# A change to a kernel

A Trainium2 kernel in Tile. Each change is traced through the code before it is run; then its result is given, and at the end why.

## The inputs

From the reference program:

~~~python
D_MODEL = 1024
BATCH = 1
SEQ = 2048
DEPTH = 1
DEC_BATCH = 8
DEC_SEQ = 8
PAST_LEN = 2048
PAGE_SIZE = 128
ATTN_WIDTH = D_MODEL // 2
POOL_WIDTH = D_MODEL - ATTN_WIDTH
HEAD_DIM = 64
N_HEADS = ATTN_WIDTH // HEAD_DIM
N_KV_HEADS = 2
GROUP = N_HEADS // N_KV_HEADS
WINDOW = 128
BLOCK = 128
ROPE_THETA = 10000.0
POOL_WINDOWS = (2, 4, 8, 16)
N_POOL_GROUPS = len(POOL_WINDOWS)
POOL_CG = POOL_WIDTH // N_POOL_GROUPS
POOL_BUF = max(POOL_WINDOWS) - 1
D_FF = 4 * D_MODEL
PLE_DIM = 256
EPS = 1e-6
Q_COLS = N_HEADS * HEAD_DIM
KV_COLS = N_KV_HEADS * HEAD_DIM
IN_COLS = Q_COLS + 2 * KV_COLS + POOL_WIDTH
NEG = -1e30
kernel_name = "hymba_pool_swa_sink_decoder_step"
_drawn_inputs = setup_inputs
def setup_inputs(seed: int = 0) -> dict:
    key = jax.random.key(seed)
    ks = jax.random.split(key, 24)
    f32 = jnp.float32
    nrm = lambda k, s: jax.random.normal(k, s, f32)
    gain = lambda k, n: 1.0 + 0.1 * nrm(k, (DEPTH, n))
    return {
        "x_prompt": nrm(ks[0], (BATCH, SEQ, D_MODEL)),
        "x_sample": nrm(ks[1], (DEC_BATCH, DEC_SEQ, D_MODEL)),
        "state_k": nrm(ks[2], (DEPTH, DEC_BATCH, WINDOW, N_KV_HEADS, HEAD_DIM)),
        "state_v": nrm(ks[3], (DEPTH, DEC_BATCH, WINDOW, N_KV_HEADS, HEAD_DIM)),
        "state_pool": nrm(ks[4], (DEPTH, DEC_BATCH, POOL_BUF, POOL_WIDTH)),
        "p_prompt": nrm(ks[5], (DEPTH, BATCH, SEQ, PLE_DIM)),
        "p_sample": nrm(ks[6], (DEPTH, DEC_BATCH, DEC_SEQ, PLE_DIM)),
        "w_in": nrm(ks[7], (DEPTH, D_MODEL, IN_COLS)) * D_MODEL ** -0.5,
        "attn_sinks": 0.5 * nrm(ks[8], (DEPTH, N_HEADS)),
        "pool_w": nrm(ks[9], (DEPTH, N_POOL_GROUPS, POOL_CG, POOL_CG)) * POOL_CG ** -0.5,
        "pool_scale": gain(ks[10], POOL_WIDTH),
        "g_attn_out": gain(ks[11], ATTN_WIDTH),
        "g_pool_out": gain(ks[12], POOL_WIDTH),
        "w_out": nrm(ks[13], (DEPTH, ATTN_WIDTH + POOL_WIDTH, D_MODEL)) * (ATTN_WIDTH + POOL_WIDTH) ** -0.5,
        "g_pre_mix": gain(ks[14], D_MODEL),
        "g_post_mix": gain(ks[15], D_MODEL),
        "g_pre_mlp": gain(ks[16], D_MODEL),
        "g_post_mlp": gain(ks[17], D_MODEL),
        "w_up": nrm(ks[18], (DEPTH, D_MODEL, D_FF)) * D_MODEL ** -0.5,
        "w_down": nrm(ks[19], (DEPTH, D_FF, D_MODEL)) * D_FF ** -0.5,
        "w_ple": nrm(ks[20], (DEPTH, PLE_DIM, D_MODEL)) * PLE_DIM ** -0.5,
        "w_ple_gate": nrm(ks[21], (DEPTH, D_MODEL, D_MODEL)) * D_MODEL ** -0.5,
        "b_ple_gate": 0.01 * nrm(ks[22], (DEPTH, D_MODEL)),
    }
def setup_inputs(seed=0):
    import zlib
    import numpy as np
    out = dict(_drawn_inputs(seed))
    spreads = {}
    factors = {'attn_sinks': 8.0, 'b_ple_gate': 57.55}
    for name, (base, spread) in spreads.items():
        noise = np.random.default_rng([zlib.crc32(name.encode()), seed]).standard_normal(out[name].shape)
        drawn = base * np.exp(spread * noise) if base else spread * noise
        out[name] = __import__('jax').numpy.asarray(drawn.astype(out[name].dtype))
    for name, factor in factors.items():
        out[name] = (out[name] * factor).astype(out[name].dtype)
    return out
~~~

## The kernel

This version passes the check below. Parts that the changes do not touch are left out, as marked.

~~~python
# ... lines 1 to 5 stand in the diff
from concourse import mybir
from concourse._compat import with_exitstack
F32 = mybir.dt.float32
F32R = mybir.dt.float32r
BF16 = mybir.dt.bfloat16
AF = mybir.ActivationFunctionType
ALU = mybir.AluOpType
PSUM = bass.MemoryType.PSUM
P = 128
D = 1024
SEQ = 2048
NDEC = 8
TDEC = 8
NS = NDEC * TDEC
PAST = 2048
WIN = 128
HD = 64
NH = 8
DFF = 4096
# ... lines 25 to 28 left out
NT = SEQ // P
# ... lines 30 to 33 left out
C_ICNT = C_SMASK + 2 * 192
C_HOT = C_ICNT + 64
C_COLS = C_HOT + 4
ORDER = "f f f f l f a f f p a f f f f f a f p f a f f l a a p"
ORDERW = "e a e f f l f f f f p a f f f e f a f f p a f f f f p a a l"
ORDER1 = "f a f f f l a f f f p f a f f f f f p l f a a a p"
# ... lines 40 to 45 stand in the diff
    c = np.zeros((P, C_COLS), np.float32)
    p = np.arange(P)[:, None]
    j = np.arange(256)[None, :]
    c[:, C_MASK : C_MASK + 256] = np.where((j > p) & (j <= p + P), 0.0, NEG)
    b4, t = p // 32, p % 8
    for q in range(2):
        o = C_SMASK + q * 192
        js = np.arange(P)[None, :]
        c[:, o : o + P] = np.where(js > t, 0.0, NEG)
        jn = np.arange(NS)[None, :]
        ok = (jn // TDEC == q * 4 + b4) & (jn % TDEC <= t)
        c[:, o + P : o + 192] = np.where(ok, 0.0, NEG)
    for g, w in enumerate(POOL_W):
# ... lines 59 to 70 left out
def trunk(ctx: ExitStack, tc: tile.TileContext, i: dict, o: dict):
    nc = tc.nc
    V, A, G, T, SY = nc.vector, nc.scalar, nc.gpsimd, nc.tensor, nc.sync
# ... lines 74 to 76 left out
    p_t = i["p_t"].rearrange("(k p) t -> p k t", p=P)
    w_in, w_out, w_up, w_down = (i[n][0] for n in ("w_in", "w_out", "w_up", "w_down"))
    w_ple, w_gate = i["w_ple"][0], i["w_ple_gate"][0]
    yp = o["y_prompt"][0]
    ys = o["y_sample"].rearrange("b t d -> (b t) d")
    def xrows(t):
        return xs if t < 0 else xp[t * P : (t + 1) * P]
    cp = ctx.enter_context(tc.tile_pool(name="cp", bufs=1))
    dp = ctx.enter_context(tc.tile_pool(name="dp", bufs=1, space=bass.MemoryType.DRAM))
    ident = cp.tile([P, P], F32, name="ident")
    G.memset(ident, 0.0)
    G.affine_select(out=ident, in_=ident, compare_op=ALU.not_equal, fill=1.0, base=0, pattern=[[-1, P]], channel_multiplier=1)
# ... lines 89 to 99 left out
    def queue(out, in_):
        tc.keep_in_program_order(SY.dma_start(out, in_))
    def lo_of(out, full, hi, eng=V):
        eng.tensor_tensor(out=out, in0=full, in1=hi.bitcast(F32), op=ALU.subtract)
    def mm3(ps, lhs, rhs, first, last):
        T.matmul(ps, lhs[0], rhs[0], start=first, stop=False)
        T.matmul(ps, lhs[0], rhs[1], start=False, stop=False)
        T.matmul(ps, lhs[1], rhs[0], start=False, stop=last)
    def rstd_of(pool, ss, n, dim, cols=1):
        r = pool.tile([P, cols], F32, tag="rst", bufs=6, name="rst")
        G.tensor_scalar(out=r[:n], in0=ss, scalar1=1.0 / dim, scalar2=EPS, op0=ALU.mult, op1=ALU.add)
        q = pool.tile([P, cols], F32, tag="rsq", bufs=6, name="rsq")
        G.tensor_tensor(out=q[:n], in0=r[:n], in1=mhalf[:n].to_broadcast([n, cols]) if cols > 1 else mhalf[:n], op=ALU.pow)
        return q
    def pool(stack, name, bufs=1, **k):
        return stack.enter_context(tc.tile_pool(name=name, bufs=bufs, reuse_waits="tile", **k))
    def halves(x):
        return x[:, 0:4], x[:, 4:8]
    class Ring:
        def __init__(self, stack, name, k, **how):
            self.name, self.n, self.stack, self.how = name, 0, stack, how
            self.slots = []
            self.more(k)
        def more(self, k, stack=None):
            for _ in range(k):
                self.slots.append(pool(stack or self.stack, f"{self.name}{len(self.slots)}", **self.how))
# ... lines 126 to 130 left out
        def tile(self, shape, dt, slot=None, **k):
            p = slot or self.slots[self.n % len(self.slots)]
            self.n += slot is None
            return p.tile(shape, dt, tag=self.name, bufs=1, name=self.name, **k)
# ... lines 135 to 138 left out
    def sumsq(few, src, n, junk):
        ss = few.tile([P, 1], F32, tag="ss", bufs=3, name="ss")
        A.activation(out=junk[:n], in_=src, func=AF.Square, accum_out=ss[:n])
        return rstd_of(few, ss[:n], n, D)
    def fold(into, ps, tag="y", bufs=2, rows=512):
        s = into.tile([P, 512], F32, tag=tag, bufs=bufs, name="fold", padded_shape=[P, rows])
        V.tensor_copy(s[:NS], ps[NS:])
        V.tensor_tensor(out=ps[:NS], in0=ps[:NS], in1=s[:NS], op=ALU.add)
    def mmt(t, ps, a, w, first, last, more=False):
# ... lines 148 to 150 left out
        both = (ps, a, w[0])
# ... lines 152 to 156 left out
    def split_into(dst, src, copy, eng=V):
        copy(out=dst[:, 0], in_=src)
        lo_of(dst[:, 1], src, dst[:, 0], eng)
    class Mixed:
        def __init__(self, stack):
            self.wo = [pool(stack, f"wo{k}") for k in range(8)]
            self.msp, self.mrp = pool(stack, "msp"), pool(stack, "mrp")
            self.early = pool(stack, "early")
            self.w, self.m, self.z = {}, {}, {}
# ... lines 166 to 179 left out
        def product(self, t, nh, bank, into=None):
# ... lines 181 to 183 left out
            pab = [bank.tile([P, 512], F32, tag="acc", name="pab") for _ in range(2)]
# ... lines 185 to 211 left out
    with ExitStack() as sa:
        sw = sa.enter_context(ExitStack())
        wp = sw.enter_context(tc.tile_pool(name="wp", bufs=1, reuse_waits="tile"))
        fp = sw.enter_context(tc.tile_pool(name="fp", bufs=2, reuse_waits="tile"))
        ca = sa.enter_context(tc.tile_pool(name="ca", bufs=1, side="right", reuse_waits="tile"))
        pa = sa.enter_context(tc.tile_pool(name="pa", bufs=2, side="right", reuse_waits="tile"))
        scp = sa.enter_context(tc.tile_pool(name="scp", bufs=2, space=PSUM))
        tr = sa.enter_context(tc.tile_pool(name="tr", bufs=2, space=PSUM))
# ... lines 220 to 223 left out
            ps = tr.tile([P, 4, P], F32, tag="tr", name="spin")
# ... lines 225 to 243 left out
        pw = ca.tile([P, 2, 4, P], F32R, name="pw")
        def load_w_in(k, part):
            c0, cw = (0, 768) if part == 0 else (768, 512)
            raw = over.pool.tile([P, cw], F32, tag="raw", bufs=9, name="raw", padded_shape=[P, 768])
# ... lines 248 to 253 left out
            raw, sc = (over.pool.tile([P, 512], F32, tag="raw", bufs=9, name="raw", padded_shape=[P, 768]) for _ in range(2))
# ... lines 255 to 270 left out
            xt = fp.tile([P, 8, P], F32, tag="xt", bufs=2, name="xt")
# ... lines 272 to 288 left out
            cs = fp.tile([P, 128], F32, tag="cs", bufs=2, name="cs")
            r0 = SEQ if t < 0 else t * P
            queue(cs[:n], i["rope"][r0 : r0 + n])
            junk = fp.tile([P, D], BF16, tag="junk", bufs=1, name="junk")
# ... lines 293 to 371 left out
                    ps = tr.tile([P, 4, P], F32R, tag="tr", name="trk")
# ... lines 373 to 383 left out
                        ps = tr.tile([P, 4, P], F32R, tag="tr", name="trq")
# ... lines 385 to 400 left out
                    d = dp.tile([NS, c], F32, name="fresh")
# ... lines 402 to 410 left out
                pr = over.pool.tile([P, 4, 256], F32, tag="pr", bufs=2, name="pr")
# ... lines 412 to 452 left out
            part = over.pool.tile([P, 4, P], F32, tag="part", bufs=1, name="part")
# ... lines 454 to 457 left out
                    ps = tr.tile([P, 4, P], F32, tag="tr", name="trp")
                    for hh in range(4):
                        T.transpose(ps[:, hh, :], pr[:, hh, kb * P : (kb + 1) * P], ident)
                    pt = over.pool.tile([P, 2, 4, P], F32R, tag="pt", bufs=3, name="pt")
# ... lines 462 to 487 left out
            ps = tr.tile([P, 4, P], F32, tag="tr", name="tru")
# ... lines 489 to 560 left out
            ps = tr.tile([P, 512], F32, tag="tr", name="trq")
# ... lines 562 to 616 left out
                pt = tr.tile([P, 2, 2, P], F32, tag="tr", name="trps")
# ... lines 618 to 634 left out
        over_s = tc.tile_pool(name="over_s", bufs=1, side="right", reuse_waits="tile")
# ... lines 636 to 679 left out
        last = iter(())
        for t in range(-1, NT):
# ... lines 682 to 690 left out
            if t < 0:
# ... lines 692 to 696 left out
                over.pool = sa.enter_context(tc.tile_pool(name="over_p", bufs=1, side="right", reuse_waits="tile"))
                run(f)
            else:
                e = split_w_out((t - 3) % 4, (t - 3) // 4) if 3 <= t < 11 else iter(())
                if t == NT - 1:
                    sw.close()
                    s2 = ctx.enter_context(ExitStack())
                    mixed = Mixed(s2)
                    bank = sw.enter_context(tc.tile_pool(name="first", bufs=2, space=PSUM, reuse_waits="tile"))
                    e = mixed.first(bank)
                order = {NT - 2: ORDER1, NT - 1: ORDER2}.get(t, ORDERW if 3 <= t < 11 else ORDER)
                weave(order, a=attention(t, kp, qT, mix, sq), p=p, f=f, l=last, e=e)
                last = finish(t, mix, sq)
        run(last)
        sw.close()
    with ExitStack() as sb:
        acc = pool(sb, "acc", 6, space=PSUM)
        trb = pool(sb, "trb", 2, space=PSUM)
        def pairs_of(tp):
            return (2 * tp, 2 * tp + 1) if tp >= 0 else (-1,)
        def wid(tp):
            return P if tp >= 0 else NS // 2
        def pieces(tp):
            at = tp * P if tp >= 0 else NT // 2 * P
            end, out = at + wid(tp), []
            c = at
            while c < end:
                n = min(end, (c // UP_N + 1) * UP_N) - c
                out.append((c // UP_N, c % UP_N, c - at, n))
                c += n
            return out
        N_BLOCKS = (SEQ + NS) // 2 // UP_N
        A11, A12, A22, S1, S2, S3, S4 = range(7)
        hfd = [dp.tile([P, 7, 4, UP_N], F32, name=f"hfd{b}") for b in range(N_BLOCKS)]
# ... lines 731 to 736 stand in the diff
            eng.tensor_tensor(out=s[:, 2], in0=a11, in1=a21, op=ALU.subtract)
            eng.tensor_tensor(out=s[:, 3], in0=a12, in1=s[:, 1], op=ALU.subtract)
        s2r = sb.enter_context(ExitStack())
        with s2:
            p2 = pool(s2r, "p2", side="right")
            gpost, gmlp = rows_of(p2, "g_post_mix"), rows_of(p2, "g_pre_mlp")
            def mix_out(t, nh):
                if t not in mixed.z:
                    mixed.z[t] = p2.tile([P, D], F32, tag="z", bufs=2, name="z")
                    mixed.load(t)
                for _ in mixed.product(t, nh, acc, p2):
                    pass
            added = {}
            def first_residual(t):
                n = tn(t)
                z = mixed.z[t]
                xt = p2.tile([P, D], F32, tag="xt", bufs=2, name="xt")
                SY.dma_start(xt[:n], xrows(t))
                rs = sumsq(p2, z[:n], n, p2.tile([P, D], BF16, tag="junk", bufs=1, name="junk"))
# ... lines 756 to 758 left out
                rs = sumsq(p2, xt[:n], n, z)
# ... lines 760 to 765 left out
                    ps = trb.tile([P, 4, P], F32, tag="tr", name="trx")
# ... lines 767 to 810 left out
        def products(rounds):
            last = []
            for quads in rounds:
# ... lines 814 to 824 left out
                last = quads
            for q in last:
                q.end()
        with ExitStack() as s3:
# ... lines 829 to 844 left out
            def load_ops(b, ks=OPS):
                o7 = {}
                for k in ks:
                    f = sp3.tile([P, 4, UP_N], F32)
                    SY.dma_start(f, hfd[b][:, k])
                    o7[k] = ops[PLACES[b][OPS.index(k)]].tile([P, 2, 4, UP_N], F32R)
                    split_into(o7[k], f, A.copy)
                return o7
            def space():
                operands(NT // 2 - 1, *late_h)
                s2r.close()
# ... lines 856 to 861 stand in the diff
                def rows(dst, r, c):
                    c0 = j * 256 + c * P
                    SY.dma_start(dst, w_up[r * 512 : (r + 1) * 512, c0 : c0 + P].rearrange("(k p) f -> p k f", p=P))
                def put(src):
                    g = g3.tile([P, 2, 4, P], F32R)
                    split_into(g, src, A.copy)
                    return g
                def diff(t, x, y):
                    V.tensor_tensor(out=t, in0=x, in1=y, op=ALU.subtract)
                rows(b11, 0, 0)
                if b == 0:
                    rows(t3, 0, 1)
# ... lines 874 to 886 left out
            class UpQuad:
                def __init__(self, b, j, o7, w):
                    self.b, self.j, self.o7, self.w = b, j, o7, w
                def begin(self):
                    self.r = p3.tile([P, 2, 2, UP_N], F32, tag="r", bufs=2, name="r")
                    if self.ahead:
                        self.ahead()
                def bank(self):
                    return acc.tile([P, 512], F32, tag="acc", name="up")[:, :UP_N]
                def product(self, ps, op, k, fresh):
                    a, w = self.o7[op], self.w[k]
                    for c in range(4):
                        l = (w[:, 0, c], w[:, 1, c])
                        r = (a[:, 0, c], a[:, 1, c])
                        st = fresh and c == 0
                        T.matmul(ps, l[0], r[0], start=st, stop=False, skip_group_check=not fresh)
                        T.matmul(ps, l[0], r[1], start=False, stop=False, skip_group_check=not fresh)
                        T.matmul(ps, l[1], r[0], start=False, stop=c == 3, skip_group_check=not fresh)
                def snap(self, ps):
                    s = p3.tile([P, UP_N], F32, tag="snap", bufs=4, name="snap")
                    with tc.high_priority():
                        A.copy(out=s, in_=ps)
                    return s
                def out(self, ps, s, h, c):
                    t = p3.tile([P, UP_N], F32, tag="t", bufs=2, name="t")
                    with tc.high_priority():
                        V.tensor_tensor(out=t, in0=ps, in1=s, op=ALU.add)
                        V.scalar_tensor_tensor(out=self.r[:, c, h], in0=t, scalar=0.0, in1=t, op0=ALU.max, op1=ALU.mult)
                def p1(self):
                    self.x = self.bank()
                    self.product(self.x, A11, 0, True)
                    self.s1 = self.snap(self.x)
                def p2(self):
                    y = self.bank()
                    self.product(y, A12, 1, True)
                    self.out(y, self.s1, 0, 0)
                def p6(self):
                    self.product(self.x, S2, 2, False)
                    self.s2 = self.snap(self.x)
                def p7(self):
                    self.z = self.bank()
                    self.product(self.z, S3, 3, True)
                def p5(self):
                    self.product(self.x, S1, 4, False)
                    self.out(self.z, self.snap(self.x), 1, 1)
                def end(self):
# ... lines 933 to 940 left out
                    for tp in range(-1, NT // 2):
                        for blk, off, c0, n in pieces(tp):
                            if blk == self.b:
                                dst = ffd[tp][:, 2 * self.j : 2 * self.j + 2, :, c0 : c0 + n].rearrange("p c h n -> p (c h) n")
                                SY.dma_start(dst, r[:, :, off : off + n])
            def up_rounds():
                todo = [(b, j) for b in range(N_BLOCKS) for j in range(DFF // 256)]
# ... lines 948 to 951 left out
                def begin(k):
                    if k < len(rounds):
                        coming[k] = up_weights(*todo[k])
                        next(coming[k])
# ... lines 956 to 963 left out
                sp3.slots.append(sp_late.slots[0])
                sp3.n = 1
                o7s[0].update(load_ops(0, OPS[5:]))
# ... lines 967 to 969 left out
                behind = {
                    0: {"p6": late_first, "p5": lambda: residual_late(1)},
                    1: {"p6": turn_late, "p5": turn_late},
                    2: {"p2": space},
                }
                for k, r in enumerate(rounds):
# ... lines 976 to 981 stand in the diff
                        q.ahead, q.then = None, {}
                    quads[-1].ahead = ahead
                    quads[-1].then = behind.get(k, {})
                    yield quads
# ... lines 986 to 992 stand in the diff
        raws.how = {}
        raws.more(1)
        turned8 = Ring(sb, "ms", 3)
        def wtile(src):
# ... lines 997 to 1035 stand in the diff
                def quarter(k, c):
                    rows = w_down[g * 512 : (g + 1) * 512, c * 512 : (c + 1) * 512].rearrange("(j k p) f -> k p j f", k=2, p=P)
                    q = raws.tile([P, 2, 512], F32)
                    load = SY.dma_start(q, rows[k])
                    if g > 0:
                        tc.keep_in_program_order(load)
                    return q
                def diff(t, x, y):
                    tc.keep_in_program_order(G.tensor_tensor(out=t, in0=x, in1=y, op=ALU.subtract))
                    return t
                b11, b21 = quarter(0, 0), quarter(1, 0)
                yield wtile(b11)
                yield wtile(b21)
                b12, b22 = quarter(0, 1), quarter(1, 1)
                t1 = diff(b11, b12, b11)
                t2 = diff(raws.tile([P, 2, 512], F32), b22, t1)
# ... lines 1052 to 1073 left out
            class DownQuad:
                def __init__(self, g, tp, o7, w):
                    self.g, self.tp, self.o7, self.w = g, tp, o7, w
                def begin(self):
                    if self.ahead:
                        self.ahead()
                def bank(self):
                    return acc.tile([P, 512], F32, tag="acc", name="dn")
                def product(self, ps, op, k, fresh):
                    m, c0, step = self.o7[op]
                    w = self.w[k]
                    for j in range(2):
                        l = (m[:, 0, c0 + step * j], m[:, 1, c0 + step * j])
                        r = (w[:, 0, j], w[:, 1, j])
                        T.matmul(ps, l[0], r[0], start=fresh and j == 0, stop=False, skip_group_check=not fresh)
                        T.matmul(ps, l[0], r[1], start=False, stop=False, skip_group_check=not fresh)
                        T.matmul(ps, l[1], r[0], start=False, stop=j == 1, skip_group_check=not fresh)
                def add(self, ps, h, c, first=False):
# ... lines 1092 to 1097 left out
                def p1(self):
                    self.x = self.bank()
                    self.product(self.x, A11, 0, True)
                    self.add(self.x, 0, 0, True)
                def p2(self):
                    y = self.bank()
                    self.product(y, A12, 1, True)
                    self.add(y, 0, 0)
                def p6(self):
                    self.product(self.x, S2, 2, False)
                    self.add(self.x, 1, 0, True)
                def p7(self):
                    self.z = self.bank()
                    self.product(self.z, S3, 3, True)
                def p5(self):
                    self.product(self.x, S1, 4, False)
                    self.add(self.x, 1, 1, True)
                    self.add(self.z, 1, 1)
                def end(self):
                    self.product(self.x, S4, 5, False)
# ... lines 1118 to 1123 stand in the diff
                m = few.tile([P, 4, P], F32R, tag="mss", bufs=1, name="mss")
                A.copy(out=m[:, :, :NS], in_=fr)
                lo_of(m[:, :, NS:], fr, m[:, :, :NS])
                return m
            def sample_down(g, w, m):
                def add(ps, c, first):
                    z = zs[-1][:, c * 512 : (c + 1) * 512]
                    with tc.high_priority():
                        if first and g == 0:
                            A.copy(out=z, in_=ps)
                        else:
                            V.tensor_tensor(out=z, in0=ps, in1=z, op=ALU.add)
                def product(ps, odd, wk, first, last, more=False):
                    for j in range(2):
                        mmt(-1, ps, m[:, 2 * j + odd], (wk[:, 0, j], wk[:, 1, j]), first and j == 0, last and j == 1, more)
                x, y = (acc.tile([P, 512], F32, tag="acc", name="dn") for _ in range(2))
# ... lines 1140 to 1146 left out
            def fold_sample():
                z = zs[-1]
                for c in range(2):
                    ns = slice(c * 512, c * 512 + 512)
                    s = few.tile([P, 512], F32, tag="mss", bufs=1, name="fold")
                    V.tensor_copy(s[:NS], z[NS:, ns])
                    V.tensor_tensor(out=z[:NS, ns], in0=z[:NS, ns], in1=s[:NS], op=ALU.add)
            def down_quads():
                n_groups, n_pairs = DFF // 512, NT // 2
                todo = [(g, tp) for g in range(n_groups) for tp in range(n_pairs)]
                ws = {0: list(down_weights(0))}
                held, coming = {0: ff_operands(0, 0)}, {}
                def quad(k):
                    g, tp = todo[k]
                    q = DownQuad(g, tp, held.pop(k), ws[g])
                    def ahead():
# ... lines 1163 to 1165 left out
                        if g == 1 and tp == 7:
                            queue(o["new_k_sample"][0, :, : WIN - TDEC], i["state_k"][0, :, TDEC:])
                            queue(o["new_v_sample"][0, :, : WIN - TDEC], i["state_v"][0, :, TDEC:])
                            queue(o["new_pool_sample"][0, :, : HALO - TDEC], i["state_pool"][0, :, TDEC:])
                        if tp == 0:
                            coming[-1] = sample_operands(g)
                        if tp == 2:
                            sample_down(g, ws[g], coming[-1])
                        if g + 1 < n_groups:
                            if tp >= 2:
                                w = ws.setdefault(g + 1, [])
                                w += islice(coming.setdefault(g + 1, down_weights(g + 1)), 2 if tp == 7 else 1)
                        else:
# ... lines 1179 to 1188 stand in the diff
                for k in range(n - 2):
                    q = quad(k)
                    if k == n - 3:
                        q.then = {"p2": lambda: held.update({n - 1: ff_operands(*todo[n - 1])})}
# ... lines 1193 to 1258 stand in the diff
    ("new_k_prompt", (1, 1, WIN, 2, HD)),
    ("new_v_prompt", (1, 1, WIN, 2, HD)),
    ("new_pool_prompt", (1, 1, HALO, 512)),
    ("new_k_sample", (1, NDEC, WIN, 2, HD)),
    ("new_v_sample", (1, NDEC, WIN, 2, HD)),
    ("new_pool_sample", (1, NDEC, HALO, 512)),
]
_INS = [
    "x_prompt", "x_sample", "state_k", "state_v", "state_pool", "p_prompt", "p_sample", "w_in", "attn_sinks", "pool_w",
    "pool_scale", "g_attn_out", "g_pool_out", "w_out", "g_pre_mix", "g_post_mix", "g_pre_mlp", "g_post_mlp", "w_up",
    "w_down", "w_ple", "w_ple_gate", "b_ple_gate",
# ... lines 1270 to 1297 left out
~~~

## The check

Each version is built for the chip and then run in the instruction-level simulator with its race detector on. The run must end, and the outputs must be finite and agree with the reference within bounds. A version can fail by a data race, a semaphore race, a deadlock, NaN or inf, wrong values, a read of memory that it has not written, or a refusal by the build. The simulator fills memory that was never written with NaN and refuses most reads of bytes that still belong to an earlier tile. Tile gives a tile its slot at its first write; tiles of one tag take their slots in the order in which the code first writes them, while other ready work may be reordered; a deadlock over slots is found when the kernel is built. The race detector takes semaphore waits and drains, with what follows from them, as order. Queue order serves between TensorE's matmuls and transposes, except in the row-tile case below; on another engine it does not order a compute instruction's write after an earlier compute instruction's read, whatever the distance. It also counts as data races, when nothing orders them, two engines on one PSUM bank and 32-partition quadrant, reads included; two matmuls from different row tiles of one tiling mode into one bank and quadrant; and two Pool instructions in which different Q7 cores both read or both write the same 16 partitions, the cores being counted from each operand's start partition. A wait on an engine's compute instruction covers its earlier compute instructions. Most reads of SBUF or PSUM bytes last written under another tensor's name are refused, padding included.

## Change 1, to the kernel above

~~~diff
--- before.py
+++ after.py
@@ -1,5 +1,5 @@
 from contextlib import ExitStack, nullcontext
-from itertools import islice, zip_longest
+from itertools import cycle, islice, zip_longest
 import numpy as np
 import concourse.bass as bass
 import concourse.tile as tile
@@ -40,6 +40,8 @@
 ORDER2 = "e a p l a a e l a p e a e p e e"
 ORDER0 = "f a f a a p a a p a a f f f a f p f"
 UP_N = 352
+SPILLED = (1, 2, 3, 4, 5)
+GATE_ORDER = (0, 6, 7, 1, 2, 3, 4, 5)
 def tn(t):
     return NS if t < 0 else P
 def constant_table():
@@ -731,6 +733,9 @@
         ffd = {tp: dp.tile([P, DFF // P, 2, wid(tp)], F32, name=f"ffd{tp + 1}") for tp in range(-1, NT // 2)}
         upt = [dp.tile([P, 4, 4, P], F32, name=f"upt{j}") for j in range(DFF // 256)]
         x1d = {t: dp.tile([P, D], F32, name=f"x1d{t + 1}") for t in range(-1, NT)}
+        gwd = [[dp.tile([P, 2, 2, 512], F32, name=f"gwd{k}{u}") for u in range(2)] for k in range(7)]
+        pld = {tp: [dp.tile([P, 2, 512], F32, name=f"pld{tp + 1}{k}") for k in range(2)] for tp in range(-1, NT // 2)}
+        zd = {tp: dp.tile([P, 2, D], F32, name=f"zd{tp}") for tp in SPILLED}
         def a_sums(eng, s, a11, a12, a21, a22):
             eng.tensor_tensor(out=s[:, 0], in0=a21, in1=a22, op=ALU.add)
             eng.tensor_tensor(out=s[:, 1], in0=s[:, 0], in1=a11, op=ALU.subtract)
@@ -856,6 +861,73 @@
                 for n in ("x0", "x1"):
                     ops[n] = Ring(s3, n, 1)
                 g3.first(3)
+            def gate_sums(st):
+                gw = pool(st, "gw")
+                for c in range(4):
+                    raw = gw.tile([P, 7, 512], F32, tag="raw", bufs=1, name="graw")
+                    b11, b21, t2, t3, t1, b22, t4 = (raw[:, k] for k in range(7))
+                    for dst, r, h in ((b11, 0, 0), (t3, 0, 1), (b22, 1, 1), (b21, 1, 0)):
+                        SY.dma_start(dst, w_gate[r * 512 + c * P : r * 512 + c * P + P, h * 512 : h * 512 + 512])
+                    yield
+                    for t, x, y in ((t1, t3, b11), (t2, b22, t1), (t3, b22, t3), (t4, b21, t2)):
+                        G.tensor_tensor(out=t, in0=x, in1=y, op=ALU.subtract)
+                    yield
+                    for k in range(7):
+                        w = gw.tile([P, 2, 512], F32R, tag="w", bufs=1, name="gw")
+                        split_into(w, raw[:, k], A.copy)
+                        yield
+                        SY.dma_start(gwd[k][c // 2][:, :, c % 2], w.bitcast(F32))
+            def embeddings(st):
+                ep = pool(st, "ep")
+                todo = [(nh, t) for nh in range(2) for t in range(-1, NT)]
+                raw, split, out = {}, {}, {}
+                def load(k):
+                    if k < len(todo):
+                        t = todo[k][1]
+                        n, c0 = tn(t), t * P if t >= 0 else SEQ
+                        raw[k] = ep.tile([P, 2, P], F32, tag="pt", bufs=2, name="pt")
+                        SY.dma_start(raw[k][:, :, :n], p_t[:, :, c0 : c0 + n])
+                def part(k):
+                    if k < len(todo):
+                        n = tn(todo[k][1])
+                        split[k] = ep.tile([P, 2, 2, P], F32R, tag="pe", bufs=2, name="pe")
+                        split_into(split[k][:, :, :, :n], raw.pop(k)[:, :, :n], A.copy)
+                def store(k):
+                    if k in out:
+                        nh, t = todo[k]
+                        h = t % 2 if t >= 0 else 0
+                        SY.dma_start(pld[t // 2][nh ^ h][: tn(t), h], out.pop(k)[: tn(t)])
+                load(0)
+                for k, (nh, t) in enumerate(todo):
+                    if t < 0:
+                        w = ep.tile([P, 2, 2, 512], F32R, tag="w", bufs=1, name="pw")
+                        for c in range(2):
+                            r = ep.tile([P, 512], F32, tag="raw", bufs=1, name="pr")
+                            SY.dma_start(r, w_ple[c * P : c * P + P, nh * 512 : nh * 512 + 512])
+                            yield
+                            split_into(w[:, :, c], r, A.copy)
+                            yield
+                    if k == 0:
+                        part(0)
+                        load(1)
+                        yield
+                    load(k + 2)
+                    part(k + 1)
+                    n = tn(t)
+                    pe = split.pop(k)
+                    ps = trb.tile([P, 512], F32, tag="tr", name="pl")
+                    for c in range(2):
+                        mm3(ps[:n], (pe[:, 0, c, :n], pe[:, 1, c, :n]), (w[:, 0, c], w[:, 1, c]), c == 0, c == 1)
+                    out[k] = ep.tile([P, 512], F32, tag="pl", bufs=2, name="plo")
+                    A.mul(out=out[k][:n], in_=ps[:n], mul=0.5)
+                    store(k - 1)
+                    yield
+                store(len(todo) - 1)
+            def beside():
+                for what in (gate_sums, embeddings):
+                    with ExitStack() as st:
+                        yield from what(st)
+            aside = beside()
             def up_weights(b, j):
                 raw = raw3.tile([P, 7, 4, P], F32)
                 b11, b21, b22, t2, t3, t1, t4 = (raw[:, k] for k in range(7))
@@ -976,6 +1048,8 @@
                     quads = [UpQuad(*r[0], o7s[r[0][0]], held.pop(k))]
                     def ahead(k=k, b=r[-1][0], j=r[-1][1]):
                         begin(1) if k == 0 else prepare(k + 1)
+                        for _ in islice(aside, 2 if k > 2 else 0):
+                            pass
                         if j == DFF // 256 - 2 and b + 1 < N_BLOCKS:
                             o7s[b + 1] = load_ops(b + 1)
                     for q in quads:
@@ -986,7 +1060,15 @@
             products(up_rounds())
         raws = Ring(sb, "raws", 4, side="right")
         zp = pool(sb, "zp", side="right")
-        zs = {t: zp.tile([P, D], F32, name=f"z{t + 1}") for t in range(-1, NT)}
+        zs = {-1: zp.tile([P, D], F32, name="zsample")}
+        zr = Ring(sb, "z", NT // 2, side="right")
+        zr.how = {}
+        pair_rows = {}
+        def rows_at(tp, slot):
+            z = pair_rows[tp] = zr.tile([P, 2, D], F32, slot=zr.slots[slot])
+            zs.update({2 * tp: z[:, 0], 2 * tp + 1: z[:, 1]})
+        for tp in range(NT // 2):
+            rows_at(tp, tp)
         few = pool(sb, "few")
         wr = Ring(sb, "wr", 10)
         wr.slots = [wr.slots[k] for k in (4, 5, 6, 0, 1, 2, 3, 7, 8, 9)]
@@ -997,39 +1079,46 @@
             w = wr.tile([P, 2, 2, 512], F32R)
             split_into(w, src, A.copy)
             return w
-        def gate_unit(load):
-            raw = raws.tile([P, 2, 512], F32)
-            queue(raw, load.rearrange("(k p) f -> p k f", p=P))
-            return wtile(raw)
-        wgs, wps = {}, {}
-        def gate_weights():
-            for nh in range(2):
-                ns = slice(nh * 512, nh * 512 + 512)
-                for u in range(4):
-                    wgs[u, nh] = gate_unit(w_gate[u * 256 : (u + 1) * 256, ns])
-                    yield
-                wps[nh] = gate_unit(w_ple[:, ns])
-                yield
-        gate_loads = gate_weights()
+        def whole(ring, k, shape=(P, 2, 8, P), dt=F32R):
+            return ring.tile(list(shape), dt, slot=ring.slots[k])
+        wg = {}
+        def gate_units(*places):
+            for p in places:
+                k, u = divmod(len(wg), 2)
+                w = wr.tile([P, 2, 2, 512], F32R) if p is None else whole(*p, (P, 2, 2, 512))
+                SY.dma_start(w.bitcast(F32), gwd[k][u])
+                wg[k, u] = w
         gpost = None
-        def second_residual(t):
-            m = turned8.tile([P, 2, 8, P], F32R)
+        opd = {}
+        def second_rows(t, junk):
             n = tn(t)
             z = zs[t]
-            xt = raws.tile([P, D], F32)
+            xt = raws.tile([P, D], F32, slot=raws.slots[0])
             SY.dma_start(xt[:n], x1d[t][:n])
-            rs = sumsq(few, z[:n], n, m.rearrange("p a c n -> p (a c n)")[:, :D])
+            rs = sumsq(few, z[:n], n, junk)
             V.scalar_tensor_tensor(out=z[:n], in0=z[:n], scalar=rs[:n], in1=gpost[:n], op0=ALU.mult, op1=ALU.mult)
-            V.tensor_tensor(out=z[:n], in0=xt[:n], in1=z[:n], op=ALU.add)
+            G.tensor_tensor(out=z[:n], in0=xt[:n], in1=z[:n], op=ALU.add)
+        def turn_rows(t, put):
+            n = tn(t)
             for j in range(2):
                 ps = trb.tile([P, 4, P], F32, tag="tr", name="trx")
                 for c in range(4):
-                    T.transpose(ps[:, c, :n], z[:n, (4 * j + c) * P : (4 * j + c + 1) * P], ident[:n, :n])
-                js = slice(4 * j, 4 * j + 4)
-                lo = m[:, 1, js] if t >= 0 else m[:, 0, js, NS:]
-                A.copy(out=m[:, 0, js, :n], in_=ps[:, :, :n])
-                lo_of(lo, ps[:, :, :n], m[:, 0, js, :n])
-            return m
+                    T.transpose(ps[:, c, :n], zs[t][:n, (4 * j + c) * P : (4 * j + c + 1) * P], ident[:n, :n])
+                put(slice(4 * j, 4 * j + 4), ps[:, :, :n])
+        def gate_sum_operands(tp, h, s, s23, s14, a22):
+            (a11, a12), (a21, b22) = halves(h[:, 0]), halves(h[:, 1])
+            s1, s2 = next(s), next(s)
+            G.tensor_tensor(out=s1, in0=a21, in1=b22, op=ALU.add)
+            G.tensor_tensor(out=s2, in0=s1, in1=a11, op=ALU.subtract)
+            split_into(s23[:, :, 0:4], s2, A.copy)
+            split_into(s14[:, :, 0:4], s1, A.copy)
+            s3 = next(s)
+            G.tensor_tensor(out=s3, in0=a11, in1=a21, op=ALU.subtract)
+            split_into(s23[:, :, 4:8], s3, A.copy)
+            G.tensor_tensor(out=s2, in0=a12, in1=s2, op=ALU.subtract)
+            split_into(s14[:, :, 4:8], s2, A.copy)
+            split_into(a22, b22, A.copy)
+            opd[tp] |= {S2: (s23, 0), S3: (s23, 4), S1: (s14, 0), S4: (s14, 4), A22: (a22, 0)}
         with ExitStack() as s4:
             p4 = pool(s4, "p4")
             def down_weights(g):
@@ -1118,6 +1207,8 @@
                     self.add(self.x, 0, 1, True)
                     self.product(self.z, A22, 6, False)
                     self.add(self.z, 1, 0)
+                    if self.g == DFF // 512 - 1 and self.tp in SPILLED:
+                        SY.dma_start(zd[self.tp], pair_rows[self.tp])
             def sample_operands(g):
                 fr = p4.tile([P, 4, NS], F32, tag="s", bufs=1, name="frs", padded_shape=[P, 4, 256])
                 SY.dma_start(fr, ffd[-1][:, 4 * g : 4 * g + 4].rearrange("p c h n -> p c (h n)"))
@@ -1179,10 +1270,21 @@
                             if tp == 1:
                                 gpost = raws.tile([P, D], F32, slot=raws.slots.pop())
                                 SY.dma_start(gpost, i["g_post_mlp"].to_broadcast([P, D]))
-                            if 2 <= tp <= 4:
-                                next(gate_loads)
+                            if 1 <= tp <= 3:
+                                gate_units(None)
                             if tp == 3:
                                 fold_sample()
+                            if tp in (2, 3):
+                                second_rows(tp - 2, whole(raws, 2, (P, D), F32))
+                            if tp == 4:
+                                first_h.append(whole(zr, 1, (P, 2, 8, P), F32))
+                                t1 = whole(zr, 2)
+                                opd[0] = {A11: (t1, 0), A12: (t1, 4)}
+                                turn_rows(0, lambda js, ps: A.copy(out=first_h[0][:, 0, js], in_=ps))
+                                split_into(t1, first_h[0][:, 0], A.copy)
+                                second_rows(-1, whole(raws, 2, (P, D), F32))
+                            if tp == 5:
+                                turn_rows(1, lambda js, ps: A.copy(out=first_h[0][:, 1, js], in_=ps))
                     q.ahead, q.then = ahead, {}
                     return q
                 n = len(todo)
@@ -1193,66 +1295,206 @@
                     yield [q]
                 q, r = quad(n - 2), quad(n - 1)
                 q.ahead = r.ahead = None
-                def more(k, tile=None):
-                    for _ in islice(gate_loads, k):
-                        pass
-                    if tile is not None:
-                        normed[tile] = second_residual(tile)
-                r.then = {"p2": lambda: more(2, 0), "p6": lambda: more(1), "p7": lambda: more(1), "p5": lambda: more(1)}
+                def sums():
+                    gate_units((zr, 5))
+                    s = [whole(raws, k, (P, 2, 4, P), F32) for k in (1, 0)]
+                    gate_sum_operands(0, first_h[0], (s[k // 2][:, k % 2] for k in range(3)), whole(zr, 3), whole(zr, 4), whole(raws, 2, (P, 2, 4, P)))
+                    gate_units((zr, 1), (turned8, 1), None)
+                def sample():
+                    m = whole(raws, 3, (P, 8, P))
+                    opd[-1] = m
+                    def put(js, ps):
+                        A.copy(out=m[:, js, :NS], in_=ps)
+                        lo_of(m[:, js, NS:], ps, m[:, js, :NS])
+                    turn_rows(-1, put)
+                    gate_units(None)
+                r.then = {"p2": sums, "p6": lambda: gate_units(None), "p7": sample, "p5": lambda: gate_units(None, None)}
                 yield [q, r]
-            normed = {}
+            first_h = []
             products(down_quads())
+            gate_units((turned8, 2), None, None)
         with ExitStack() as s5:
             p5 = pool(s5, "p5")
-            def embedding(t):
-                n = tn(t)
-                c0 = t * P if t >= 0 else SEQ
-                pt = p5.tile([P, 2, P], F32, tag="pt", bufs=2, name="pt")
-                SY.dma_start(pt[:, :, :n], p_t[:, :, c0 : c0 + n])
-                pe = p5.tile([P, 2, 2, P], F32R, tag="pe", bufs=2, name="pe")
-                split_into(pe[:, :, :, :n], pt[:, :, :n], A.copy)
-                return pe
             bgate = rows_of(p5, "b_ple_gate")
-            order = [0, 1, -1, *range(2, NT)]
-            pes = [embedding(t) for t in order[:2]]
-            for _ in gate_loads:
-                pass
-            def gate(t, m, pe, end):
-                n = tn(t)
-                def embed(nh):
-                    pl = acc.tile([P, 512], F32, tag="acc", name="pl")
-                    wp = wps[nh]
+            places = cycle([(turned8, 0), (zr, 2), (zr, 3), (zr, 4)])
+            pl_places = [1]
+            def small_sums():
+                while True:
+                    yield p5.tile([P, 4, P], F32, tag="s", bufs=2, name="s")
+            h5 = {}
+            def next_rows(tp, k):
+                second_rows(2 * tp + k, few.tile([P, D], BF16, tag="mss", bufs=1, name="junk"))
+            def next_turn(tp, k):
+                if k == 0:
+                    h5[tp] = p5.tile([P, 2, 8, P], F32, tag="h", bufs=1, name="h")
+                h = h5[tp]
+                turn_rows(2 * tp + k, lambda js, ps: A.copy(out=h[:, k, js], in_=ps))
+                if k == 0:
+                    t1 = whole(*next(places))
+                    opd[tp] = {A11: (t1, 0), A12: (t1, 4)}
+                    split_into(t1, h[:, 0], A.copy)
+            def next_sums(tp):
+                s23, s14 = whole(*next(places)), whole(*next(places))
+                gate_sum_operands(tp, h5.pop(tp), small_sums(), s23, s14, whole(raws, 2, (P, 2, 4, P)))
+            def embedded(tp, k):
+                pl = whole(raws, pl_places[0], (P, 2, 512), F32)
+                pl_places.append(pl_places.pop(0))
+                n = tn(-1) if tp < 0 else P
+                SY.dma_start(pl[:n], pld[tp][k][:n])
+                return pl
+            class GateQuad:
+                def __init__(self, tp, end):
+                    self.tp, self.last = tp, end
+                def begin(self):
+                    self.pl = [embedded(self.tp, 0), None]
+                def bank(self):
+                    return acc.tile([P, 512], F32, tag="acc", name="pg")
+                def product(self, ps, op, k, fresh, cs=slice(0, 512)):
+                    m, c0 = opd[self.tp][op]
+                    for c in range(4):
+                        w = wg[k, c // 2]
+                        l = (m[:, 0, c0 + c], m[:, 1, c0 + c])
+                        r = (w[:, 0, c % 2, cs], w[:, 1, c % 2, cs])
+                        T.matmul(ps[:, cs], l[0], r[0], start=fresh and c == 0, stop=False, skip_group_check=not fresh)
+                        T.matmul(ps[:, cs], l[0], r[1], start=False, stop=False, skip_group_check=not fresh)
+                        T.matmul(ps[:, cs], l[1], r[0], start=False, stop=c == 3, skip_group_check=not fresh)
+                def bias(self, c):
+                    return bgate[:, c * 512 : c * 512 + 512]
+                def place(self):
+                    return p5.tile([P, 512], F32, tag="y", bufs=5, name="y")
+                def snap(self, ps):
+                    s = self.place()
+                    with tc.high_priority():
+                        A.copy(out=s, in_=ps)
+                    G.tensor_tensor(out=s, in0=s, in1=self.bias(0), op=ALU.add)
+                    return s
+                def plus(self, out, ps, s):
+                    with tc.high_priority():
+                        V.tensor_tensor(out=out, in0=ps, in1=s, op=ALU.add)
+                def out(self, h, c, y, cs=slice(0, 512)):
+                    t = 2 * self.tp + h
+                    oc = slice(c * 512 + cs.start, c * 512 + cs.stop)
+                    y = y[:, cs]
+                    A.activation(out=y, in_=y, func=AF.Tanh, scale=0.5)
+                    V.scalar_tensor_tensor(out=y, in0=y, scalar=1.0, in1=self.pl[h ^ c][:, h, cs], op0=ALU.add, op1=ALU.mult)
+                    V.tensor_tensor(out=y, in0=y, in1=zs[t][:, oc], op=ALU.add)
+                    SY.dma_start(yp[t * P : t * P + P, oc], y)
+                def p1(self):
+                    self.x = self.bank()
+                    self.product(self.x, A11, 0, True)
+                    self.s1 = self.snap(self.x)
+                def p2(self):
+                    y = self.bank()
+                    self.product(y, A12, 1, True)
+                    self.plus(self.s1, y, self.s1)
+                    self.out(0, 0, self.s1)
+                def p6(self):
+                    self.product(self.x, S2, 2, False)
+                    self.s2 = self.snap(self.x)
+                def p7(self):
+                    self.z = self.bank()
+                    self.product(self.z, S3, 3, True)
+                def p5(self):
+                    self.product(self.x, S1, 4, False)
+                    y = self.place()
+                    self.plus(y, self.x, self.bias(1))
+                    self.plus(y, self.z, y)
+                    self.out(1, 1, y)
+                    self.pl[1] = embedded(self.tp, 1)
+                def end(self):
+                    self.product(self.x, S4, 5, False)
+                    y = self.place()
+                    self.plus(y, self.x, self.bias(1))
+                    self.out(0, 1, y)
+                    step = 256 if self.last else 512
+                    for c0 in range(0, 512, step):
+                        cs = slice(c0, c0 + step)
+                        self.product(self.z, A22, 6, False, cs)
+                        self.plus(self.s2[:, cs], self.z[:, cs], self.s2[:, cs])
+                        self.out(1, 0, self.s2, cs)
+            class GateSample(GateQuad):
+                def __init__(self):
+                    self.tp, self.last = -1, False
+                def begin(self):
+                    self.pl = [None, None]
+                def product(self, ps, at, k, first, last, more=False):
+                    for c in range(4):
+                        w = wg[k, c // 2]
+                        mmt(-1, ps, opd[-1][:, at + c], (w[:, 0, c % 2], w[:, 1, c % 2]), first and c == 0, last and c == 3, more)
+                def fold_out(self, y, c):
+                    f = self.place()
+                    V.tensor_copy(f[:NS], y[NS:])
+                    V.tensor_tensor(out=y[:NS], in0=y[:NS], in1=f[:NS], op=ALU.add)
+                    y = y[:NS]
+                    G.tensor_tensor(out=y, in0=y, in1=self.bias(c)[:NS], op=ALU.add)
+                    oc = slice(c * 512, c * 512 + 512)
+                    A.activation(out=y, in_=y, func=AF.Tanh, scale=0.5)
+                    V.scalar_tensor_tensor(out=y, in0=y, scalar=1.0, in1=self.pl[c][:NS, 0], op0=ALU.add, op1=ALU.mult)
+                    V.tensor_tensor(out=y, in0=y, in1=zs[-1][:NS, oc], op=ALU.add)
+                    SY.dma_start(ys[:, oc], y)
+                def copied(self, ps):
+                    s = self.place()
+                    with tc.high_priority():
+                        A.copy(out=s, in_=ps)
+                    return s
+                def p1(self):
+                    self.x = self.bank()
+                    self.product(self.x, 0, 0, True, True)
+                    self.s1 = self.copied(self.x)
+                def p2(self):
+                    y = self.bank()
+                    self.product(y, 4, 1, True, True)
+                    self.plus(self.s1, y, self.s1)
+                    self.pl[0] = embedded(-1, 0)
+                    self.fold_out(self.s1, 0)
+                def p6(self):
+                    self.product(self.x, 0, 4, False, False, True)
+                def p7(self):
+                    self.product(self.x, 4, 5, False, True, True)
+                    self.pl[1] = embedded(-1, 1)
+                    self.fold_out(self.copied(self.x), 1)
+                    pl_places.append(3)
+                def p5(self):
+                    pass
+                def end(self):
+                    pass
+            def gate_rounds():
+                q = GATE_ORDER
+                n = len(q)
+                x2 = {0: 0, 1: 6, 2: 7}
+                def load(i):
+                    x2[i] = x2[i - 3]
+                    rows_at(q[i], x2[i])
+                    SY.dma_start(pair_rows[q[i]], zd[q[i]])
+                def both(tp):
                     for k in range(2):
-                        mm3(pl[:n], (pe[:, 0, k, :n], pe[:, 1, k, :n]), (wp[:, 0, k], wp[:, 1, k]), k == 0, k == 1)
-                    return pl
-                for nh in range(2):
-                    cw = 256 if end and nh == 1 else 512
-                    if cw == 256:
-                        pl = embed(nh)
-                    for c0 in range(0, 512, cw):
-                        cs = slice(c0, c0 + cw)
-                        oc = slice(nh * 512 + c0, nh * 512 + c0 + cw)
-                        pg = acc.tile([P, 512], F32, tag="acc", name="pg")[:, :cw]
-                        for k in range(8):
-                            wk = wgs[k // 2, nh]
-                            a = (m[:, 0, k], m[:, 1, k]) if t >= 0 else m[:, 0, k]
-                            mmt(t, pg, a, (wk[:, 0, k % 2, cs], wk[:, 1, k % 2, cs]), k == 0, k == 7)
-                        if t < 0:
-                            fold(p5, pg)
-                        if cw == 512:
-                            pl = embed(nh)
-                        y = p5.tile([P, 512], F32, tag="y", bufs=2, name="y")[:n, :cw]
-                        V.tensor_tensor(out=y, in0=pg[:n], in1=bgate[:n, oc], op=ALU.add)
-                        A.activation(out=y, in_=y, func=AF.Tanh, scale=0.5)
-                        V.scalar_tensor_tensor(out=y, in0=y, scalar=1.0, in1=pl[:n, cs], op0=ALU.add, op1=ALU.mult)
-                        V.scalar_tensor_tensor(out=y, in0=y, scalar=0.5, in1=zs[t][:n, oc], op0=ALU.mult, op1=ALU.add)
-                        yr = ys if t < 0 else yp[t * P : (t + 1) * P]
-                        SY.dma_start(yr[:, oc], y)
-            for k, t in enumerate(order):
-                pe = pes[k] if k < 2 else embedding(t)
-                if k + 1 < len(order):
-                    normed[order[k + 1]] = second_residual(order[k + 1])
-                gate(t, normed.pop(t), pe, k + 1 == len(order))
+                        next_rows(tp, k)
+                for i, tp in enumerate(q):
+                    quad = GateQuad(tp, i == n - 1)
+                    if i == 0:
+                        quad.then = {
+                            "p2": lambda: next_rows(q[1], 0),
+                            "p6": lambda: next_rows(q[1], 1),
+                            "p5": lambda: next_turn(q[1], 0),
+                        }
+                        yield [quad]
+                        quad = GateSample()
+                        quad.then = {"p2": lambda: next_turn(q[1], 1), "p6": lambda: next_sums(q[1]), "p5": lambda: both(q[2])}
+                        yield [quad]
+                        continue
+                    def p2(i=i):
+                        if i + 2 < n:
+                            load(i + 2)
+                        if i + 1 < n:
+                            next_turn(q[i + 1], 0)
+                    quad.then = {"p2": p2}
+                    if i + 1 < n:
+                        quad.then["p6"] = lambda i=i: next_turn(q[i + 1], 1)
+                        quad.then["p7"] = lambda i=i: next_sums(q[i + 1])
+                    if i + 2 < n:
+                        quad.then["p5"] = lambda i=i: both(q[i + 2])
+                    yield [quad]
+            products(gate_rounds())
 _OUTS = [
     ("y_prompt", (1, SEQ, D)),
     ("y_sample", (NDEC, TDEC, D)),
~~~

### Trace

1. Hunks in order.
- Import of `cycle`; constants `SPILLED`, `GATE_ORDER`.
- New DRAM tiles `gwd` (7×2), `pld` (9×2), `zd` (pairs 1 to 5).
- `gate_sums` and `embeddings` write `gwd` and `pld`. They use pools `gw`, `ep` and PSUM tag `tr`, chained in generator `aside`.
- `ahead` of the up rounds pulls two steps of `aside` when `k > 2`.
- `zs` becomes views of pair tiles in ring `zr` (8 slots), plus `zsample`.
- `gate_units`, `second_rows`, `turn_rows` and `gate_sum_operands` replace the old gate loading and `second_residual`.
- `DownQuad.end` spills pairs 1 to 5 to `zd` at g = 7.
- The last down group starts the gate operands in slots of `raws`, `zr`, `turned8` and `wr`.
- Phase 5 becomes `GateQuad` and `GateSample` on `acc`, tags `y`, `s`, `h`, `mss`.

2. Does `aside` run to its end? `N_BLOCKS` = 1056 // 352 = 3, so `todo` has 48 entries. `quads` takes `r[0]` only, which points to one entry per round. The building of `rounds` and `q.begin()` inside `products` are partly left out. Rounds 3 to 47 give 45 × 2 = 90 pulls.
`gate_sums` yields 4 × (1 + 1 + 7) = 36 times. `embeddings` yields 34 (one per item) + 2 × 4 (weights) + 1 (k = 0) = 43. The total is 79. Pull 80 runs `store(33)` and closes `ep`. Since 80 ≤ 90, all stores are issued. The last `gwd[6][1]` store follows the last yield of `gate_sums` and runs on pull 37.

3. Pool lifetimes. `gw` opens at round 3, after `space` ran at round 2 `p2` and opened rings `x0`, `x1`. `gw` closes before `ep` opens, and `ep` closes by round 42. No printed line opens another pool in that window. `gw` needs 14 + 4 KiB, `ep` about 20 KiB; the SBUF total cannot be formed.

4. Tags in `embeddings`. `pt` has `bufs=2`: trip k writes `load(k + 2)` while `raw[k + 1]` is live, and `raw[k]` was consumed by `part(k)` one trip earlier. That makes two live tiles. `pe` holds k and k + 1; `pl` holds `out[k]` and `out[k - 1]` until `store(k - 1)`. At k = 17 the new `w` (`bufs=1`) follows the matmuls of k = 16, so no cycle forms.
Index: t = -1 gives `pld[-1][nh][:64, 0]`; `embedded(-1, k)` reads `pld[-1][k][:64]`, both halves, so half 1 is DRAM never written. The check counts "a read of memory that it has not written". The DMA copies that half into `pl`, and only `self.pl[c][:NS, 0]` is consumed.

5. Does step 4 fail? `pld[-1][k]` has shape [P, 2, 512]. `store` for t < 0 sets `h = 0` on both visits (k = 0 writes `pld[-1][0][:64, 0]`, k = 17 writes `pld[-1][1][:64, 0]`). No line writes `[:64, 1]`. The read `SY.dma_start(pl[:n], pld[tp][k][:n])` covers `[:64, 0:2, 0:512]`. Never-written memory is filled with NaN, so the DMA moves 64 × 512 NaN values into SBUF. No compute reads them. Refusal applies to bytes last written under another name. Pool `dp` has `bufs=1`, lives for the whole kernel, and the name `pld00` is fresh, so these bytes have no earlier owner on the printed lines. The NaN stays in an unused half. This is the riskiest access; it turns into a failure only if the DMA read itself is flagged.
A name clash was also tested: `f"pld{tp + 1}{k}"` gives pld00 to pld81, all distinct, and `gwd{k}{u}` likewise.

6. Prompt embeddings. Tile (h, column nh) sits in `pld[tp][nh ^ h][:, h]`; `out` reads `self.pl[h ^ c][:, h]`. `out(0,0)` and `out(1,1)` use `pl[0]`, `out(0,1)` and `out(1,0)` use `pl[1]`, loaded after `out(1,1)` in `p5`. For quad 0 both use `raws` slot 1 in turn. The factor 0.5 moved into `A.mul`, giving (tanh + 1) × 0.5·pl + z as before.

7. Weight order. `raw[:, k]` is b11, b21, t2, t3, t1, b22, t4 with t1 = b12 − b11, t2 = b22 − t1, t3 = b22 − b12, t4 = b21 − t2. Quads use A11·0, A12·1, S2·2, S3·3, S1·4, S4·5, A22·6. C22 = x(P1 + P6 + P5) + P7; C12 = x + S4·b22; C21 = (P1 + P6) + z with z = P7 + A22·t4. The standard form subtracts A22(t2 − b21), which equals adding A22·t4. Biases: column 0 for `s1`, `s2`, column 1 for the others.
Sample: column 0 = a1·b11 + a2·b21; column 1 = x(a1·b11) + a1·t1 + a2·b22 = a1·b12 + a2·b22. The body of `mmt` is left out.

8. Count of `gate_units`: 3 (tp 1 to 3) + 1 + 3 (`sums`) + 1 (`p6`) + 1 (`sample`) + 2 (`p5`) + 3 = 14 = 7 × 2. Eleven go... recount of `None`: 3 + 1 + 1 + 1 + 2 + 2 = 10, the size of `wr`; four go to `zr` 5, `zr` 1, `turned8` 1 and 2. The seven group-7 weights are replaced in ring order after `p2`, `p6`, `p7`, `p5` and the end; the last two come after `products` returns.

9. Reuse of `zr`. Slot 1 is taken in `ahead` at tp = 4, slot 2 also. If `end` of the previous quad is deferred past `begin`, pairs 1 and 2 have still ended by then. `second_rows(0)` at tp = 2 needs pair 0 ended, which holds. Slots 3, 4, 5 are taken at `p2` of quad 7, after pair 5's spill. `first_h` in slot 1 is last read by `gate_sum_operands` before `gate_units((zr, 1), ...)`. The first three sums come from `s[0][:,0]`, `s[0][:,1]`, `s[1][:,0]`, and the fourth overwrites `s2`; Tile tracks that write after the split's reads.

10. Phase 5 slots. `places` gives q[1]: `turned8` 0, `zr` 2, 3; quad 0 held `zr` 2, 3, 4, and its `end` is traced before the sample's `p6`. Next come `zr` 4, `turned8` 0, `zr` 2: t1 of pair 6 is dead after its `p2`, but `zr` 2 holds `s23` of pair 6, last read at `p7`, before `then["p7"]`. `a22` in `raws` slot 2 is rewritten at `p7` of quad i while `end` of quad i, traced later, reads `opd[self.tp][A22]`.

11. Does that close? The old tile's readers are traced later, but a slot is given at first write after release. The final split waits for `end`'s A22 matmuls. `end` needs `pl[1]` and ScalarE `Tanh`, which the scheduler may place ahead since the split is not ready. The next quad needs `a22` only at its own `end`. `pl` uses slots 1 and 3, apart from slot 2, so no cycle shows. Tag `s` (`bufs=2`): `s3` replaces `s1`, already read.
`load(i + 2)` takes the slot of quad i − 1, ended before `p2` of quad i or released soon after.

12. Legality. GpSimd operands are SBUF only (`snap` copies first). `plus` has one PSUM input. `gwd` loads use `bitcast(F32)` on the SBUF side and `gwd` is F32, so SP does no cast. In the last `end`, the second matmul half and the first `plus` share a bank, which Tile serialises; no `start=True` clears the bits there.

13. Weighing. Counts, indices and arithmetic close. The riskiest new access is the read of the unwritten half of `pld[-1][k]`, closed for values by `in1=self.pl[c][:NS, 0]`. Space remains unformed. The forecast is a pass, with an unwritten-read report as the nearest alternative.

Verdict before the run: it passes the check (chance of passing: 57 in 100).

### Result

The version produced NaN or inf.

~~~text
NonfiniteError: pld00_5571 has 32768 nan elements, 50%
~~~

## Trying a fix

Step 5 found this access: `embedded(-1, 0)` reads 64 × 2 × 512 = 65536 elements of `pld00`, whose half 1, 32768 elements or 50%, no `store` writes. The simulator flags the DMA read itself. The sample load must name only half 0, for `pld01` as well.

~~~diff
--- before.py
+++ after.py
@@ -1340,6 +1340,6 @@
                 pl = whole(raws, pl_places[0], (P, 2, 512), F32)
                 pl_places.append(pl_places.pop(0))
-                n = tn(-1) if tp < 0 else P
-                SY.dma_start(pl[:n], pld[tp][k][:n])
+                n, m = (tn(-1), 1) if tp < 0 else (P, 2)
+                SY.dma_start(pl[:n, :m], pld[tp][k][:n, :m])
                 return pl
             class GateQuad:
~~~

The sample load now covers `[:64, 0:1, :]`, exactly what `store` wrote, and `fold_out` reads only `self.pl[c][:NS, 0]`. Prompt loads keep both halves, which `store` fills. No slot or space changes, and the build had already got past allocation. The remaining risk is a fault later in phase 5 that the stop at `pld00` hid, such as a race or wrong values in the quads. A pass is likelier. Chance of passing: 79 in 100.

The patched version passed the check.

The run confirms that the read of half 1 was the only fault the check had found: past it, no other NaN, race or wrong value shows (not run on a chip). The patch cures the fault, because the sample load now names only bytes that `store` wrote. It adds no wait and gives up nothing of the change. `embedded` makes both sample loads, so the same two changed lines serve `pld00` and `pld01`, and no other place needs mending.

## Why change 1 failed

The deciding rule comes from the message: NaN in the source of a DMA stops the run whether or not compute uses it. Before the change there was no DRAM staging of the embeddings. `embedding(t)` loaded `pt[:, :, :n]`, and every later use took the same n, so the short sample case read only what it had written.

The code settles the chip question: the sample consumes only `self.pl[c][:NS, 0]`, so stale bytes copied into half 1 would reach no output, and only the checker objects (not run on a chip).

The trace in hindsight. Step 4 found the read, and step 5 computed the exact number: "the DMA moves 64 × 512 NaN values into SBUF". Step 5 then let it go with "The NaN stays in an unused half", and step 13 closed it "for values by `in1=self.pl[c][:NS, 0]`". The unchecked assumption was that the simulator judges NaN only where compute or an output takes it. The printed check lists NaN and a read of unwritten memory as failures; a DMA that copies never-written, NaN-filled bytes fits both, on every schedule.

Step 11 says `pl` uses slots 1 and 3; `pl_places = [1]` holds until `pl_places.append(3)` in the sample's `p7`, so the step is true for the quads after the sample, while quad 0 and the sample use slot 1 alone. The counts 79 and 14 recount correctly; 90 does so for one `todo` entry per round, which rests on lines left out. The patched version changes none of this and passes, so the space total that step 3 could not form, and the slot orders of steps 9 to 11, hid no failure that the check finds.

To carry over. Where a new DRAM staging tile is shared in shape by full and short cases, compare the slice each store writes with the slice each load reads, case by case. A load that takes in bytes which nothing has written fails in the simulator even when those bytes are never used.
